# A change to a kernel

A Trainium2 kernel in raw Bass. Each change is traced through the code before it is run; then its result is given, and at the end why.

## The inputs

From the reference program:

~~~python
D_MODEL = 1024
BATCH = 1
SEQ = 1024
DEPTH = 1
CHUNK = 64
Q_BLOCK = 128
HEAD_DIM = 64
N_HEADS_FOX = 8
N_HEADS_DSA = 8
IDX_HEADS = 8
IDX_DIM = 64
TOPK_MAX = 256
ROPE_THETA = 10000.0
N_GROUPS = 4
EXPERTS_PER_GROUP = 8
N_EXPERTS = N_GROUPS * EXPERTS_PER_GROUP
TOP_K_INNER = 2
D_EXPERT = 512
EPS = 1e-6
W_FOX = N_HEADS_FOX * HEAD_DIM
W_DSA = N_HEADS_DSA * HEAD_DIM
IN_SPLITS = (W_FOX, W_FOX, W_FOX, N_HEADS_FOX,
             W_DSA, HEAD_DIM, HEAD_DIM,
             IDX_HEADS * IDX_DIM, IDX_DIM, IDX_HEADS,
             D_MODEL, D_MODEL)
IN_COLS = 3 * W_FOX + N_HEADS_FOX + W_DSA + 2 * HEAD_DIM + IDX_HEADS * IDX_DIM + IDX_DIM + IDX_HEADS + 2 * D_MODEL
POOL_WINDOWS = (2, 4, 8, 16)
POOL_GROUPS = len(POOL_WINDOWS)
POOL_WIDTH = D_MODEL // 2
POOL_GROUP_DIM = POOL_WIDTH // POOL_GROUPS
RNN_WIDTH = D_MODEL
RNN_HEADS = 16
RNN_HEAD_DIM = RNN_WIDTH // RNN_HEADS
RNN_CONV = 4
LRU_C = 8.0
D_FF = 3 * D_MODEL
FFN_CONV = 3
PLE_DIM = 256
N_BRANCH = 2
def setup_inputs(seed=0):
    out = dict(first_inputs(seed))
    for name, value in second_inputs(seed + 1).items():
        if name != "x":
            out[name + "_2"] = value
    return out
def setup_inputs(seed=0):
    import zlib
    import numpy as np
    out = dict(_drawn_inputs(seed))
    spreads = {}
    factors = {'norm1_g': 4.293,
     'b_gate': 8.0,
     'qn_fox': 8.0,
     'kn_fox': 8.0,
     'qn_dsa': 8.0,
     'kn_dsa': 8.0,
     'router_b_grp': 33.189,
     'router_b_exp': 30.842,
     'b_rg_gates_2': 21.748,
     'ffn_conv_b_2': 5.176,
     'g_ple_gate_2': 8.0,
     'g_ple_post_2': 3.818,
     'norm2_g': 3.838,
     'g_mix_pre_2': 2.877,
     'g_mix_post_2': 3.319,
     'pool_scale_2': 3.786,
     'g_ffn_post_2': 3.512}
    for name, (base, spread) in spreads.items():
        noise = np.random.default_rng([zlib.crc32(name.encode()), seed]).standard_normal(out[name].shape)
        drawn = base * np.exp(spread * noise) if base else spread * noise
        out[name] = __import__('jax').numpy.asarray(drawn.astype(out[name].dtype))
    for name, factor in factors.items():
        out[name] = (out[name] * factor).astype(out[name].dtype)
    return out
~~~

## The kernel

This version passes the check below. Parts that the changes do not touch are left out, as marked.

~~~python
from contextlib import ExitStack
import numpy as np
import concourse.bass as bass
from concourse import mybir
F32 = mybir.dt.float32
F32R = mybir.dt.float32r
BF16 = mybir.dt.bfloat16
I32 = mybir.dt.int32
ACT = mybir.ActivationFunctionType
ALU = mybir.AluOpType
AX = mybir.AxisListType
ds = bass.ds
P = 128
D = 1024
T = 1024
KD = D // P
NB = T // P
HALF = 512
# ... lines 19 to 26 left out
D_FF = 3072
# ... lines 28 to 39 left out
class Chain:
# ... lines 41 to 49 left out
    def enter(self, i, per):
        self.off, self.start, self.per = i * per, self.n, per
# ... lines 52 to 87 left out
def program(nc, A, out):
    alloc = nc.alloc_sbuf_tensor_at
    sems, suffix = {}, ""
    def S(name):
        if name not in sems:
            sems[name] = nc.alloc_semaphore(name=name + suffix)
        return sems[name]
# ... lines 95 to 104 left out
    o_bh, o_bl, o_c = o_b, o_b + 32768, o_b + 65536
    o_t = place(16384)
    wraw = alloc("wraw", [P, 2, KD, P], F32, offset=o_raw)
# ... lines 108 to 113 left out
    C = alloc("C", [P, KD, T], F32, offset=o_c)
    TT = alloc("TT", [P, 4, T], F32, offset=o_t)
    def small(name, shape, dt=F32):
        n = int(np.prod(shape[1:])) * (2 if dt == BF16 else 4)
        return alloc(name, shape, dt, offset=place((n + 31) // 32 * 32))
# ... lines 119 to 138 left out
    def vecd(name, j):
        return VEC[:, ds(j + VCOL[name], 1)]
# ... lines 141 to 239 left out
    pwh = alloc("pwh", [P, 4, P], F32R, offset=o_bh + 22528)
    pwl = alloc("pwl", [P, 4, P], F32R, offset=o_bh + 24576)
    Bl2 = alloc("Bl2", [P, 4, T], F32R, offset=o_bl + 16384)
    Cl = alloc("Cl", [P, KD, T], F32R, offset=o_c)
# ... lines 244 to 250 stand in the diff
    T4h = alloc("T4h", [P, 4, HALF], F32R, offset=o_bh + 16384)
# ... lines 252 to 260 stand in the diff
    upl = alloc("upl", [P, 2, KD, P], F32R, offset=o_bl + 8192)
    hidh = [alloc(f"hidh{i}", [P, T], F32R, offset=o_c + 24576 + 4096 * i) for i in range(2)]
    PR = alloc("PR", [P, NB, 256], F32, offset=o_bh)
# ... lines 264 to 269 left out
    acc = [nc.alloc_psum_tensor(f"acc{i}", [P, T], F32) for i in range(2)]
    XX = nc.alloc_psum_tensor("XX", [P, T], F32)
    X = [XX[:, i * HALF:(i + 1) * HALF] for i in range(2)]
    Y = nc.alloc_psum_tensor("Y", [P, T], F32)
# ... lines 274 to 283 left out
    hidTh = dram("hidTh", [D_FF, T])
    hidTl = dram("hidTl", [D_FF, T])
# ... lines 286 to 298 left out
    WUP = A["w_up_2"][0].rearrange("(k p) n -> p k n", p=P)
# ... lines 300 to 321 left out
    def product_run(pe, n0, n, ih, il, k=KD, k0=0):
        with pe.Fori(0, n // 2) as i:
# ... lines 324 to 327 left out
    def load(sp, n, r, src, k=KD, m=P, first=False, part=0):
        if not first:
            sp.wait_ge(w_lo, n - 1)
        sp.dma_start(wraw[:, r, 0:k, part:part + m], src).then_inc(w_land[r], 16)
    def load_run(sp, n0, n, src_of, k=KD):
        with sp.Fori(0, n // 2) as i:
            for r in range(2):
                load(sp, n0 + 2 * i + r, r, src_of(2 * i + r), k)
    def split(pool, n, r, land, k=KD, m=P, first=False, hi=whi, lo=wlo):
        ch = chain(pool, "pool")
# ... lines 338 to 340 left out
        ch(pool.tensor_tensor(hi[:, r, 0:k, 0:m], wraw[:, r, 0:k, 0:m], one[:, 0:1].unsqueeze(2).broadcast_to([P, k, m]),
                              ALU.mult))
        pool.tensor_tensor(lo[:, r, 0:k, 0:m], wraw[:, r, 0:k, 0:m], hi[:, r, 0:k, 0:m].bitcast(F32),
                           ALU.subtract).then_inc(w_lo, 1)
    def split_run(pool, n0, n, k=KD):
        ch = chain(pool, "pool")
        with pool.Fori(0, n // 2) as i:
            ch.enter(i, 2)
# ... lines 349 to 351 left out
    def product(pe, n, r, ih, il, k=KD, k0=0, m=P, free=None, ready=None, after=None, hi=whi, lo=wlo, arrived=None):
        hr = r if hi is whi else 0
        pe.wait_ge(w_lo, n + 1)
        if free is not None:
            pe.wait_ge(acc_free[r], free)
        for j in range(k):
            if arrived is not None and j % 2 == 0:
                pe.wait_ge(S(f"hid_in{arrived % 2}_{j // 2}"), 64 * (arrived // 2 + 1))
            if ready is not None:
                pe.wait_ge(ready[0], ready[1] + j + 1)
# ... lines 362 to 367 left out
            if after is not None and j < k - 1:
                after(j)
        last.then_inc(w_used, 1)
        if after is not None:
# ... lines 372 to 374 left out
    def ada_rows(dve, ch, total, rows, k, to=None, first=0):
        if k == first:
            ch(dve.tensor_scalar(total, rows, cact[:, 1, k:k + 1], None, ALU.mult))
        else:
            ch(dve.scalar_tensor_tensor(total if to is None else to, rows, cact[:, 1, k:k + 1], total, ALU.mult, ALU.add))
# ... lines 380 to 387 left out
        ch = chain(pool, "pool")
# ... lines 389 to 396 left out
        ch(pool.affine_select(out=causb[:], in_=causb[:], compare_op=ALU.is_ge, fill=NEG, base=0,
                              pattern=[[-1, P]], channel_multiplier=1))
        ch(pool.affine_select(out=strict[:], in_=strict[:], compare_op=ALU.is_gt, fill=0.0, base=0,
                              pattern=[[1, P]], channel_multiplier=-1))
# ... lines 401 to 427 left out
    def _(pe):
# ... lines 429 to 434 left out
        for m in range(KD):
            free = take(m % 2)
            if free is not None:
# ... lines 438 to 452 left out
        shift = [acc[1][:, 0:1]] + [XX[:, HALF * (m > 2) + m:HALF * (m > 2) + m + 1] for m in range(1, KD)]
# ... lines 454 to 456 left out
        for m in range(KD):
# ... lines 458 to 463 left out
            if m == 0:
                for h in range(2):
                    pe.matmul(XX[:, h * HALF:h * HALF + KD], ident[:], bs[:, 9, :], start=True, stop=False)
    @block.scalar
    def _(act):
        ch = chain(act, "act")
# ... lines 470 to 489 left out
    def _(dve):
        ch = chain(dve, "dve")
# ... lines 492 to 496 left out
        def rows(q, k):
            dve.wait_ge(S(f"ada_land{k}" if q else f"m_land{k}"), 16)
            end = k == SUMMED[q][-1]
            ada_rows(dve, ch, XX[:], adaraw[q][:, k, :], k, TT[:, 2 + q, :] if end else None, SUMMED[q][0])
# ... lines 501 to 555 left out
        ch = chain(act, "act")
        act.wait_ge(S(mean_done[0]), mean_done[1])
        ch(act.activation(r, Y[:], ACT.Ln, bias=eps[:]))
        ch(act.activation(r, r, ACT.Exp, scale=-0.5))
        act.sem_inc(S(tag + "_root"), 1)
    def newton_step(dve, ch, tag, r, t, to=None):
# ... lines 562 to 564 left out
        ch(dve.scalar_tensor_tensor(r if to is None else to, t, 1.5, r, ALU.add, ALU.mult))
    def tokens(h):
        return slice(h * HALF, (h + 1) * HALF)
    def product_half(pe, r, h, ih, il, done, ready=None, after=None, hi=whi, lo=wlo):
        for j in range(KD):
            if ready is not None:
                pe.wait_ge(ready[0], ready[1] + j + 1)
            o = acc[r][:, tokens(h)]
            pe.matmul(o, hi[:, r, j, :], ih[:, j, tokens(h)], start=(j == 0), stop=False)
            pe.matmul(o, hi[:, r, j, :], il[:, j, tokens(h)], start=False, stop=False)
            last = pe.matmul(o, lo[:, r, j, :], ih[:, j, tokens(h)], start=False, stop=(j == KD - 1))
            if after is not None and j < KD - 1:
                after(j)
        last.then_inc(done, 1)
        if after is not None:
            after(KD - 1)
    def mean_half(pe, h, squares, first, last, done):
        pe.matmul(Y[:, tokens(h)], meanD[:], squares[:, tokens(h)], start=first, stop=last).then_inc(done, 1)
    def root_half(act, tag, r, h, mean, done="_mean"):
        ch = chain(act, "act")
        act.wait_ge(S(tag + done), mean)
        ch(act.activation(r[:, tokens(h)], Y[:, tokens(h)], ACT.Ln, bias=eps[:]))
# ... lines 587 to 594 left out
    def high_half(act, tag, m, h, gain):
        act.activation(Ah[:, m, tokens(h)], C[:, m, tokens(h)], ACT.Copy, scale=gain(m)).then_inc(S(tag + "_hi"), 1)
# ... lines 597 to 642 left out
        ch = chain(dve, "dve")
# ... lines 644 to 827 left out
        ch = chain(act, "act")
# ... lines 829 to 954 left out
        ch = chain(dve, "dve")
# ... lines 956 to 982 left out
        z, e, l, t, fz, before = (FZ[:, k, :, :] for k in (0, 1, 2, 3, 4, 5))
# ... lines 984 to 1120 left out
    def _(pe):
# ... lines 1122 to 1154 left out
        def values(u):
            kind, j, b = units[u]
            pair = u // NB
            if u == 0:
                pe.wait_ge(S("q_normed"), 12)
            if pair and b % 4 == 0:
                pe.wait_ge(S("o_out"), 2 * (pair - 1) + b // 4 + 1)
            q = pair - 2
            if b == 0 and 0 <= q < 4:
                pe.wait_ge(S("o_out"), 2 * pair)
# ... lines 1165 to 1187 left out
        ch = chain(dve, "dve")
# ... lines 1189 to 1257 left out
        ch = chain(act, "act")
# ... lines 1259 to 1300 left out
        ch = chain(dve, "dve")
# ... lines 1302 to 1307 left out
    def _(sp):
# ... lines 1309 to 1312 left out
        def gate_pair(m, r):
            for g in range(2):
                sp.dma_start(TT[:, 2 * r + g, :], gates1[ds(m * P + g * D, P), :]).then_inc(S(f"gate_in{r}"), 16)
# ... lines 1316 to 1395 left out
        ch = chain(dve, "dve")
# ... lines 1397 to 1437 left out
    def _(act):
        ch = chain(act, "act")
# ... lines 1440 to 1449 left out
        for m in range(KD):
            if m:
                gained(m - 1)
            if m == KD - 1:
                act.wait_ge(S("shift_row_ps"), 1)
                act.wait_ge(w_used, N0["wout"] + 8)
                act.activation(SHROW[:], XX[:], ACT.Copy).then_inc(S("shift_row"), 1)
# ... lines 1457 to 1511 left out
        ch = chain(act, "act")
# ... lines 1513 to 1517 left out
        ch(act.activation(root2, root2, ACT.Exp, scale=-0.5))
# ... lines 1519 to 1540 left out
        ch = chain(pool, "pool")
# ... lines 1542 to 1548 left out
        ch = chain(dve, "dve")
# ... lines 1550 to 1599 left out
        upto, taken_by, after, before = (rNt[:, k, :] for k in range(4))
# ... lines 1601 to 1786 left out
    def _(act):
# ... lines 1788 to 1830 left out
        for j in range(2):
            act.wait_ge(w_land[j], landed[N0["pool"] + j])
            act.activation(whi[:, j, :, :], wraw[:, j, :, :], ACT.Copy).then_inc(S("pool_hi"), 1)
        result(end)
        act.wait_ge(w_land[0], landed[N0["pool"] + 2])
        act.activation(whi2[:, 0, :, :], wraw[:, 0, :, :], ACT.Copy).then_inc(S("pool_hi"), 1)
# ... lines 1837 to 1839 left out
    def _(dve):
# ... lines 1841 to 1854 left out
        def place(s):
            dve.wait_ge(S("ys_free"), s + 1)
            dve.tensor_copy(IDD[:], DST[:, ds(s, 1)]).then_inc(S("slot_dst"), 1)
# ... lines 1858 to 1865 left out
        def slot(s, first=False, last=False):
# ... lines 1867 to 1872 left out
            if not last:
                dve.wait_ge(S("xs_in"), s * 16 + 32)
                dve.tensor_copy(IDC[:], IDX[:, ds(s + 2, 1)]).then_inc(S("slot_rows"), 1)
# ... lines 1876 to 1887 left out
        def low_pool(j, hi, lo):
            dve.wait_ge(S("pool_hi"), j + 1)
            dve.tensor_tensor(lo, wraw[:, j % 2, :, :], hi.bitcast(F32), ALU.subtract).then_inc(w_lo, 1)
# ... lines 1891 to 1897 left out
        ch = chain(dve, "dve")
# ... lines 1899 to 1928 left out
    def _(sp):
        in2 = lambda c0: lambda j: W2[:, :, ds(j * P + c0, P)]
# ... lines 1931 to 1948 left out
        ch = chain(pool, "pool")
# ... lines 1950 to 1961 left out
    def _(pe):
# ... lines 1963 to 1978 left out
        for i in range(2 * KD):
            h, j = i // KD, i % KD
            pe.wait_ge(S("n3_lo"), i + 1)
            for r in range(2):
                o = acc[r][:, tokens(h)]
                pe.matmul(o, whi[:, r, j, :], Ah[:, j, tokens(h)], start=(j == 0), stop=False)
                pe.matmul(o, whi[:, r, j, :], Al[:, j, tokens(h)], start=False, stop=False)
                last = pe.matmul(o, wlo[:, r, j, :], Ah[:, j, tokens(h)], start=False, stop=(j == KD - 1))
# ... lines 1987 to 1996 left out
        ch = chain(act, "act")
# ... lines 1998 to 2016 left out
    def _(dve):
        ch = chain(dve, "dve")
# ... lines 2019 to 2021 left out
        for h in range(2):
            for m in range(KD + 1):
                if m < KD:
                    i = KD * h + m
                    dve.wait_ge(S("y_turned"), i + 1)
                    dve.scalar_tensor_tensor(C[:, m, tokens(h)], turn_banks[i % 4][:], MOD[:, 40 + m:41 + m],
                                             RG[:, m, tokens(h)], ALU.mult, ALU.add).then_inc(S("x2_done"), 1)
# ... lines 2029 to 2042 left out
    def _(pe):
        product_run(pe, N0["rx"], 8, Ah, Al)
        with pe.Fori(0, 8) as j:
# ... lines 2046 to 2060 left out
        def pooled_product(g):
# ... lines 2062 to 2064 left out
            for h in range(2):
                o = (Y, XX)[g % 2][:, h * HALF:(h + 1) * HALF]
# ... lines 2067 to 2078 left out
    def _(act):
        ch = chain(act, "act")
# ... lines 2081 to 2087 left out
        def gate_tile(j, r):
            act.wait_ge(S("gate_raw"), 2 * j + r + 1)
            ch(act.activation(TT[:, 2 + r, :], TT[:, 2 + r, :], ACT.Sigmoid))
            act.dma_start(gates2[ds(j * 2 * P + r * P, P), :], TT[:, 2 + r, :]).then_inc(S(f"gates2_st{r}"), 16)
# ... lines 2092 to 2113 left out
            act.sem_inc(S("mult"), 1)
# ... lines 2115 to 2117 left out
        with act.Fori(0, 7) as j:
            ch.enter(j, 11)
# ... lines 2120 to 2132 left out
    def _(dve):
        ch = chain(dve, "dve")
# ... lines 2135 to 2142 left out
        def pooled_unit(i):
# ... lines 2144 to 2146 left out
            step = i - (0, 3, 7, 12)[g]
            s = TT[:, g % 2, :]
            if step == 0:
                dve.wait_ge(S("u_out"), g + 1)
                ch(dve.tensor_tensor(UP[:, g, :], UP[:, g, :], R3, ALU.mult))
            elif step <= g + 1:
                widen(g, 2 ** (step - 1), (step - 1) % 2)
# ... lines 2154 to 2168 left out
        def low(j):
            weights = bdr[:, :, ds(j, 1), :].rearrange("p g a n -> p g (a n)")
# ... lines 2171 to 2198 left out
        def tile(j, last):
# ... lines 2200 to 2204 left out
            ch(dve.tensor_scalar(RZ, RZ, sp8[:, 0, ds(j, 1)], None, ALU.mult))
# ... lines 2206 to 2223 left out
        def pooled_out(g):
# ... lines 2225 to 2227 left out
            ch(dve.tensor_scalar(TT[:, 2, :], (Y, XX)[g % 2][:], vec("pool_scale_2", g), None, ALU.mult))
# ... lines 2229 to 2246 left out
            dve.wait_ge(S("lru_hi"), j + 1)
            ch(dve.tensor_tensor(Cl[:, j, :], C[:, j, :], Bh[:, j, :].bitcast(F32), ALU.subtract))
            dve.sem_inc(S("lru_lo"), 1)
    UP_PAIRS = D_FF // P
# ... lines 2251 to 2276 stand in the diff
        def weights(m):
            load(sp, 2 * m + N0["mix"], 0, WPO[:, :, ds(m * P, P)], k=4)
            load(sp, 2 * m + N0["mix"] + 1, 1, WRO[:, :, ds(m * P, P)])
        def gate_pair(m, r):
            for g in range(2):
                sp.dma_start(TT[:, 2 * r + g, :], gates2[ds(m * P + g * D, P), :]).then_inc(S(f"gate_in{r}"), 16)
# ... lines 2283 to 2289 left out
        with sp.Fori(1, 4) as i:
# ... lines 2291 to 2294 left out
        load_run(sp, N0["wo"], 4, lambda m: WO[:, :, ds(m * P, P)])
        sp.wait_ge(w_used, N0["mix"] + 16)
        for r in range(2):
            sp.dma_start(uraw_first[:, r, :, :], WUP[:, :, r * D_FF:r * D_FF + P]).then_inc(S("uraw_first"), 16)
        sp.wait_ge(S("x2T_st"), 16 * KD)
        sp.dma_start(RG[:], tiles(x2T)).then_inc(S("x2T_in"), 16)
        load_run(sp, N0["wo"] + 4, 4, lambda m: WO[:, :, ds(m * P + HALF, P)])
        for r in range(2):
            sp.wait_ge(w_lo, N0["wo"] + 7 + r)
            sp.dma_start(wraw[:, r, :, :], WUP[:, :, P + r * D_FF:P + r * D_FF + P]).then_inc(S("uraw_first"), 16)
    @block.gpsimd
    def _(pool):
        ch = chain(pool, "pool")
        with pool.Fori(0, 8) as i:
            ch.enter(i, 2)
# ... lines 2310 to 2313 left out
        def first_tile(r):
# ... lines 2315 to 2317 left out
            pool.sem_inc(S("u_first"), 1)
        pool.wait_ge(S("uraw_first"), 32)
        for m in range(4, 8):
            if m < 6:
                first_tile(m - 4)
# ... lines 2323 to 2329 stand in the diff
        fourth_sum(pool, 1, 1)
        last_low(pool, 1, 1)
        def sums(m, odd, land):
            pool.wait_ge(S(f"uraw{odd}"), land)
            first_sums(pool, m, odd)
            third_sum(pool, m, odd, US4)
            fourth_sum(pool, m, odd)
# ... lines 2337 to 2344 stand in the diff
        pe.wait_ge(S("n4_sq7"), h + 1)
        mean_half(pe, h, TT[:, 1, :], False, True, S("n4_mean"))
    @block.tensor
    def _(pe):
        pe.wait_ge(S("py_lo"), 4)
        product(pe, N0["mix"], 0, Bl, Bl2, 4, free=take(0))
        product(pe, N0["mix"] + 1, 1, Bh, Cl, free=take(1), ready=(S("lru_lo"), 0))
        with pe.Fori(0, 7) as m:
# ... lines 2353 to 2356 left out
        product(pe, N0["wo"], 0, Ah, Al, free=take(0), ready=(S("merged"), 0))
# ... lines 2358 to 2366 left out
        product_half(pe, 0, 1, Ah, Al, w_used, after=mean4)
# ... lines 2368 to 2370 left out
    def _(dve):
        ch = chain(dve, "dve")
        with dve.Fori(0, 4) as i:
            ch.enter(i, 8)
# ... lines 2375 to 2388 left out
    def _(act):
        ch = chain(act, "act")
        with act.Fori(0, 4) as i:
# ... lines 2392 to 2395 left out
    lo_tok, hi_tok = tokens(0), tokens(1)
    T_sum = (lambda k: C[:, 4 + k, hi_tok], lambda k: C[:, 4 + k, lo_tok], lambda k: C[:, k, lo_tok], lambda k: C[:, k, hi_tok])
    T_hi = (lambda k: T2h[:, k, :], lambda k: T4h[:, k, :], lambda k: Ah[:, k, hi_tok], lambda k: T3h[:, k, :])
    T_lo = (lambda k: T2l[:, k, :], lambda k: T4l[:, k, :], lambda k: Al[:, k, hi_tok], lambda k: T3l[:, k, :])
    X11 = (lambda k: Ah[:, k, lo_tok], lambda k: Al[:, k, lo_tok])
    X21 = (lambda k: Ah[:, 4 + k, lo_tok], lambda k: Al[:, 4 + k, lo_tok])
    X22 = (lambda k: Ah[:, 4 + k, hi_tok], lambda k: Al[:, 4 + k, hi_tok])
    XT2, XT4, XT1, XT3 = (tuple(f) for f in zip(T_hi, T_lo))
    UBANKS = [[X[0], X[1], Y[:, lo_tok], Y[:, hi_tok]],
# ... lines 2405 to 2411 stand in the diff
            act.wait_ge(S("std_used"), 2)
        else:
            act.wait_ge(S("u_used"), 7 * m - 7 + i + 1)
        if i in (1, 2, 3, 5):
            act.wait_ge(S("u_sums"), 4 * m + {2: 1, 1: 2, 3: 3, 5: 4}[i])
        act.activation(UWH[:, i, :, :], weight_source(i, uraw[odd], first), ACT.Copy).then_inc(S("u_hi"), 1)
    def weight_low(dve, m, i, odd, first=False):
        dve.wait_ge(S("u_hi"), 7 * m + i + 1)
        dve.tensor_tensor(UWL[:, i, :, :], weight_source(i, uraw[odd], first), UWH[:, i, :, :].bitcast(F32), ALU.subtract)\
           .then_inc(S("u_lo"), 1)
    def conv_first(act, n, p, stored):
        act.wait_ge(S("ug"), n + 1)
        act.wait_ge(S(f"hid_st{p}"), stored)
        act.activation(hidden(p), ug[:], ACT.Identity, bias=vecd("ffn_conv_b_2", n), scale=vecd("ffn_conv_w_2", n + 48))\
# ... lines 2426 to 2429 left out
    def hidden_high(act, n, p):
        act.wait_ge(S("hid"), n + 1)
        act.activation(hidh[p][:], hidden(p), ACT.Copy).then_inc(S("hid_hi"), 1)
    gain5 = lambda m: vec("g_ffn_pre_2", m)
    R4, R5 = TT[:, 2, :], TT[:, 3, :]
    @block.scalar
    def _(act):
        ch = chain(act, "act")
# ... lines 2438 to 2445 left out
        def sixth(h):
            if h == 0:
                act.wait_ge(S("wo_half"), 1)
                act.wait_ge(S("n4_sum"), 5)
                act.wait_ge(S("u_first"), 2)
            else:
                act.wait_ge(w_used, N0["wo"] + 7)
            act.activation(TT[:, 0, tokens(h)], acc[0][:, tokens(h)], ACT.Square).then_inc(S("n4_sq"), 1)
            ch(act.activation(C[:, 6, tokens(h)], acc[0][:, tokens(h)], ACT.Copy))
            if h == 1:
                act.sem_inc(acc_free[0], 1)
        def seventh(h):
# ... lines 2458 to 2462 left out
            act.activation(TT[:, 1, tokens(h)], acc[1][:, tokens(h)], ACT.Square).then_inc(S("n4_sq7"), 1)
            ch(act.activation(C[:, 7, tokens(h)], acc[1][:, tokens(h)], ACT.Copy))
# ... lines 2465 to 2467 left out
        def row5(h, m):
            x, t = RG[:, m, tokens(h)], tokens(h)
# ... lines 2470 to 2472 left out
                act.wait_ge(S("n5_sum"), KD * h + m - 1)
            act.activation(TT[:, m % 2, t], x, ACT.Square).then_inc(S("n5_sq"), 1)
            act.activation(C[:, m, t], x, ACT.Copy, scale=gain5(m)).then_inc(S("n5_scaled"), 1)
# ... lines 2476 to 2481 stand in the diff
        seventh(0)
        root_half(act, "n4", R4, 0, 2)
        sixth(1)
# ... lines 2485 to 2495 left out
        root_half(act, "n5", R5, 0, KD, "_sum")
        second_high(1)
        root_half(act, "n5", R5, 1, 2 * KD, "_sum")
        act.wait_ge(S("x3T_st0"), 16 * 4)
        for k in range(4):
            sum_high(0, k)
        act.wait_ge(S("x3T_st1"), 16 * 4)
        for k in range(4):
# ... lines 2504 to 2523 stand in the diff
            if land is not None:
                act.wait_ge(S(f"uraw{1 - p}"), land)
                weight_high(act, n + 1, 0, 1 - p)
            gelu(act, n, 1 - p)
            if land is not None:
                weight_high(act, n + 1, 1, 1 - p)
            hidden_high(act, n, 1 - p)
            if land is not None:
                for i in range(2, 7):
                    weight_high(act, n + 1, i, 1 - p)
        for i in range(4, 7):
            weight_high(act, 1, i, 1, True)
            if i == 4:
# ... lines 2537 to 2551 stand in the diff
        hidden_high(act, UP_PAIRS - 1, 0)
    @block.vector
    def _(dve):
        ch = chain(dve, "dve")
# ... lines 2556 to 2562 left out
        def seventh(h):
            dve.wait_ge(S("n4_sq"), 7 + h)
            ch(dve.tensor_tensor(TT[:, 2, tokens(h)], TT[:, 2, tokens(h)], TT[:, 0, tokens(h)], ALU.add))
            dve.sem_inc(S("n4_sum"), 1)
        def added(h, m):
            c, x = C[:, m, tokens(h)], RG[:, m, tokens(h)]
            ch(dve.scalar_tensor_tensor(c, c, vec("g_mix_post_2", m), R4[:, tokens(h)], ALU.mult, ALU.mult))
# ... lines 2570 to 2573 left out
        def t1(k):
            dve.wait_ge(S("n5_scaled"), KD + k + 1)
            dve.tensor_tensor(C[:, k, lo_tok], C[:, k, hi_tok], C[:, k, lo_tok], ALU.subtract).then_inc(S("t_sum"), 1)
        def t3(k):
            dve.wait_ge(S("n5_scaled"), KD + 4 + k + 1)
            dve.tensor_tensor(C[:, k, hi_tok], C[:, 4 + k, hi_tok], C[:, k, hi_tok], ALU.subtract).then_inc(S("t_sum"), 1)
        def t2(k):
            dve.wait_ge(S("t_sum"), k + 1)
            dve.tensor_tensor(C[:, 4 + k, hi_tok], C[:, 4 + k, hi_tok], C[:, k, lo_tok], ALU.subtract).then_inc(S("t_sum"), 1)
        def t4(k):
            dve.wait_ge(S("t_sum"), 8 + k + 1)
            dve.tensor_tensor(C[:, 4 + k, lo_tok], C[:, 4 + k, lo_tok], C[:, 4 + k, hi_tok], ALU.subtract).then_inc(S("t_sum"), 1)
        def sum_low(q, k):
            dve.wait_ge(S("t_hi"), 4 * q + k + 1)
            dve.tensor_tensor(T_lo[q](k), T_sum[q](k), T_hi[q](k).bitcast(F32), ALU.subtract).then_inc(S("t_lo"), 1)
        def second_low(r):
            dve.wait_ge(S("second_hi"), r + 1)
            dve.tensor_tensor(wlo[:, r, :, :], wraw[:, r, :, :], whi[:, r, :, :].bitcast(F32), ALU.subtract)\
               .then_inc(S("u_first"), 1)
# ... lines 2593 to 2616 left out
        newton_half(dve, ch, "n5", R5, R4, 0)
# ... lines 2618 to 2620 left out
        newton_half(dve, ch, "n5", R5, R4, 1)
        dve.sem_inc(S("n5_root_used"), 1)
        for k in range(4):
            t4(k)
            sum_low(0, k)
        for k in range(4):
            sum_low(1, k)
        R5h = [R5[:, lo_tok], R5[:, hi_tok]]
        dve.sem_inc(S("u_lo"), 6)
        dve.sem_inc(S("u_mid"), 3)
        for p in range(2):
            dve.sem_inc(S(f"hid_st{p}"), 32)
        def conv(n, p):
            g = hidden(p)
            dve.wait_ge(S("conv_first"), n + 1)
            for back in range(1, 3):
                ch(dve.scalar_tensor_tensor(g[:, back:], ug[:, 0:T - back], vecd("ffn_conv_w_2", n + 24 * (2 - back)),
# ... lines 2638 to 2645 stand in the diff
                dve.sem_inc(S("hid"), 1)
            if step == 2:
                dve.wait_ge(S("hid_hi"), n + 1)
                dve.tensor_tensor(hidden(p), hidden(p), hidh[p][:].bitcast(F32), ALU.subtract).then_inc(S("hid_lo"), 1)
        dve.wait_ge(S("t_lo"), 8)
# ... lines 2651 to 2735 stand in the diff
            if weights:
                weight_low(dve, n + 1, 4, 1 - p)
            result_12(n, p)
            if weights:
                weight_low(dve, n + 1, 5, 1 - p)
# ... lines 2741 to 2752 stand in the diff
    def hid_store(sp, n, p):
        sp.wait_ge(S("hid_lo"), n + 1)
        sp.dma_start(hidTh[ds(n * P, P), :], hidh[p][:].bitcast(F32)).then_inc(S(f"hid_st{p}"), 16)
        sp.dma_start(hidTl[ds(n * P, P), :], hidden(p)).then_inc(S(f"hid_st{p}"), 16)
# ... lines 2757 to 2763 left out
    LAST = 7 * BLOCKS
    @block.sync
    def _(sp):
        for m in range(KD):
# ... lines 2768 to 2779 stand in the diff
            sp.wait_ge(S("u_last_lo"), n + 1)
            raw(n + 2, p)
            hid_store(sp, n, 1 - p)
        for n in range(1, BLOCKS - 1):
            pair(n, n % 2)
        hid_store(sp, BLOCKS - 1, 0)
        sp.wait_ge(S("u_lo"), 6 * BLOCKS + 6)
        sp.wait_ge(S("u_last_lo"), BLOCKS + 1)
# ... lines 2788 to 2793 left out
        hid_store(sp, UP_PAIRS - 2, 1)
# ... lines 2795 to 2798 left out
    def _(pe):
        def part(i, bank, x, start, ready=None, after=None):
            for k in range(4):
                if ready is not None:
                    pe.wait_ge(S(ready[0]), ready[1] + k + 1)
                pe.matmul(bank, UWH[:, i, k, :], x[0](k), start=(start and k == 0), stop=False, skip_group_check=not start)
                pe.matmul(bank, UWH[:, i, k, :], x[1](k), start=False, stop=False, skip_group_check=not start)
                last = pe.matmul(bank, UWL[:, i, k, :], x[0](k), start=False, stop=(k == 3), skip_group_check=not start)
                if k == 3:
                    last.then_inc(S("u_used"), 1)
                if after is not None:
# ... lines 2810 to 2815 left out
        for h in range(2):
            for r in range(2):
                if h == 0:
                    pe.wait_ge(S("u_first"), r + 1)
# ... lines 2820 to 2842 stand in the diff
            part(1, b, XT2, True, ready[0])
            pe.wait_ge(S("u_lo"), 6 * n + 3)
            part(2, c, XT1, True, ready[2])
            pe.wait_ge(S("u_lo"), 6 * n + 4)
            part(3, d, XT3, True, ready[3])
            pe.wait_ge(S("u_lo"), 6 * n + 5)
            pe.wait_ge(S("u_p1"), n + 1)
            part(4, a, X21, False)
            pe.wait_ge(S("u_lo"), 6 * n + 6)
            pe.wait_ge(S("u_mid"), 3 * n + 2)
            part(5, c, X22, False)
            pe.wait_ge(S("u_last_lo"), n + 1)
# ... lines 2855 to 2863 stand in the diff
            for r in range(2):
                if part == 0:
                    pe.wait_ge(w_lo, n + r + 1)
                    pe.wait_ge(acc_free[r], take(r))
                for j in range(4 * part, 4 * part + 4):
                    if j % 2 == 0:
                        pe.wait_ge(S(f"hid_in0_{j // 2}"), 64)
                    for h in range(2):
                        o = acc[r][:, tokens(h)]
                        pe.matmul(o, whi[:, r, j, :], ih[:, j, tokens(h)], start=(j == 0), stop=False)
                        pe.matmul(o, whi[:, r, j, :], il[:, j, tokens(h)], start=False, stop=False)
                        last = pe.matmul(o, wlo[:, r, j, :], ih[:, j, tokens(h)], start=False, stop=(j == KD - 1))
                if part:
                    last.then_inc(w_used, 1)
    CH = D_FF // D
    p_banks = (XX, Y)
    for c in range(CH):
        n0 = N0[f"down{c}"]
        @block.sync
        def _(sp):
            for m in range(KD):
                if c or m >= 2:
                    load(sp, n0 + m, m % 2, WDN[:, c * KD:(c + 1) * KD, m * P:(m + 1) * P])
                if c == 0 and m == 2:
                    hid_store(sp, UP_PAIRS - 1, 0)
# ... lines 2889 to 2902 left out
            if c == CH - 1:
                for t in range(2):
                    sp.wait_ge(w_lo, N0["plep"] + t - 1)
                    sp.dma_start(wraw[:, t, :, :].rearrange("p (k m) n -> p k (m n)", k=2),
                                 WPP[:, :, t * HALF:(t + 1) * HALF]).then_inc(w_land[t], 16)
                load_run(sp, N0["pleg"], 8, lambda m: WPG[:, :, ds(m * P, P)])
# ... lines 2909 to 2914 left out
        def _(pe):
            hi, lo = ((Ah, Al), (Bh, Bl))[c % 2]
            if c == 0:
                pe.wait_ge(S("up_done"), BLOCKS)
# ... lines 2919 to 2932 left out
        def _(dve):
            ch = chain(dve, "dve")
            if c == 0:
                for m in range(KD):
                    if m == 6:
                        for p in range(2):
                            dve.wait_ge(S(f"hid_st{p}"), 32 + 32 * UP_PAIRS // 2)
# ... lines 2940 to 2942 left out
            elif c < CH - 1:
                with dve.Fori(0, 4) as i:
                    ch.enter(i, 2)
# ... lines 2946 to 2950 left out
                    ch.leave(4)
            else:
                for m in range(KD):
# ... lines 2954 to 2959 stand in the diff
                            dve.wait_ge(S("p_hi"), k + 1)
                            ch(dve.tensor_tensor(pTl[:, k, :], p_banks[k][:], pTh[:, k, :].bitcast(F32), ALU.subtract))
                            dve.sem_inc(S("p_lo"), 1)
# ... lines 2963 to 2982 left out
    def _(pe):
# ... lines 2984 to 3013 left out
        product(pe, N0["pleg"], 0, Bh, Bl, free=take(0), ready=(S("n7_lo"), 0), after=square_mean)
# ... lines 3015 to 3024 left out
        ch = chain(act, "act")
# ... lines 3026 to 3073 left out
    def _(dve):
        ch = chain(dve, "dve")
# ... lines 3076 to 3078 left out
        newton_step(dve, ch, "n6", R6, TT[:, 3, :], XX[:])
        dve.sem_inc(S("n6_root_used"), 1)
        dve.wait_ge(S("x3T_in"), 16 * KD)
        for m in range(KD + 1):
            if m < KD:
                ch(dve.scalar_tensor_tensor(C[:, m, :], C[:, m, :], vec("g_ffn_post_2", m), XX[:], ALU.mult, ALU.mult))
# ... lines 3085 to 3170 left out
~~~

## The check

Each version is built for the chip and then run in the instruction-level simulator with its race detector on. The run must end, and the outputs must be finite and agree with the reference within bounds. A version can fail by a data race, a semaphore race, a deadlock, NaN or inf, wrong values, a read of memory that it has not written, or a refusal by the build. The simulator fills memory that was never written with NaN and refuses most reads of bytes that still belong to an earlier tile.

## Change 1, to the kernel above

~~~diff
--- before.py
+++ after.py
@@ -244,7 +244,6 @@
     UWH = alloc("UWH", [P, 7, 4, P], F32R, offset=o_bl)
     UWL = alloc("UWL", [P, 7, 4, P], F32R, offset=o_bl + 14336)
     US = alloc("US", [P, 2, 4, P], F32, offset=o_bl + 28672)
-    uraw = [alloc("uraw0", [P, 2, KD, P], F32, offset=o_c + 8192), wraw]
     uraw_first = alloc("uraw_first", [P, 2, KD, P], F32, offset=o_c + 24576)
     T2h = alloc("T2h", [P, 4, HALF], F32R, offset=o_bh)
     T2l = alloc("T2l", [P, 4, HALF], F32R, offset=o_bh + 8192)
@@ -252,9 +251,10 @@
     T4l = alloc("T4l", [P, 4, HALF], F32R, offset=o_bh + 24576)
     T3h = alloc("T3h", [P, 4, HALF], F32R, offset=o_whi)
     T3l = alloc("T3l", [P, 4, HALF], F32R, offset=o_wlo)
-    ue = alloc("ue", [P, HALF], F32, offset=o_c)
-    uf = alloc("uf", [P, HALF], F32, offset=o_c + 2048)
-    up1 = [alloc("up10", [P, HALF], F32, offset=o_c + 4096), TT[:, 1, HALF:T]]
+    ue, US4, uf = C[:, 0, HALF:T], C[:, 1, HALF:T].rearrange("p (k n) -> p k n", k=4), C[:, 2, HALF:T]
+    up1 = [C[:, 3, HALF:T], TT[:, 1, HALF:T]]
+    uraw = [[C[:, q, 0:HALF].rearrange("p (k n) -> p k n", k=4) for q in range(4)],
+            [wraw[:, r, 4 * h:4 * h + 4, :] for r in range(2) for h in range(2)]]
     ug = alloc("ug", [P, T], F32, offset=o_c + 16384)
     uu = alloc("uu", [P, T], F32, offset=o_c + 20480)
     uph = alloc("uph", [P, 2, KD, P], F32R, offset=o_bl)
@@ -2251,26 +2251,23 @@
     BLOCKS = UP_PAIRS - 2
     US1, US2 = US[:, 0, :, :], US[:, 1, :, :]
     US3 = TT[:, 1, 0:HALF].rearrange("p (k n) -> p k n", k=4)
-    US4 = C[:, 1, HALF:T].rearrange("p (k n) -> p k n", k=4)
-    def quarters(raw):
-        return raw[:, 0, 0:4, :], raw[:, 0, 4:8, :], raw[:, 1, 0:4, :], raw[:, 1, 4:8, :]
     def first_sums(pool, m, odd):
-        a11, a12, a21, a22 = quarters(uraw[odd])
+        a11, a12, a21, a22 = uraw[odd]
         pool.wait_ge(S("u_lo"), 6 * m - 3)
         pool.tensor_tensor(US1, a21, a22, ALU.add).then_inc(S("u_sums"), 1)
         pool.wait_ge(S("u_sums"), 4 * m + 1)
         pool.tensor_tensor(US2, US1, a11, ALU.subtract).then_inc(S("u_sums"), 1)
     def third_sum(pool, m, odd, to):
-        a11, a12, a21, a22 = quarters(uraw[odd])
+        a11, a12, a21, a22 = uraw[odd]
         pool.wait_ge(S("u_lo"), 6 * m + 3 if to is US1 else 6 * m - 2)
         pool.tensor_tensor(to, a11, a21, ALU.subtract).then_inc(S("u_sums"), 1)
     def fourth_sum(pool, m, odd):
         pool.wait_ge(S("u_lo"), 6 * m)
         pool.wait_ge(S("u_sums"), 4 * m + 2)
-        pool.tensor_tensor(US3, quarters(uraw[odd])[1], US2, ALU.subtract).then_inc(S("u_sums"), 1)
+        pool.tensor_tensor(US3, uraw[odd][1], US2, ALU.subtract).then_inc(S("u_sums"), 1)
     def last_low(pool, m, odd):
         pool.wait_ge(S("u_hi"), 7 * m + 7)
-        pool.tensor_tensor(UWL[:, 6, :, :], quarters(uraw[odd])[3], UWH[:, 6, :, :].bitcast(F32), ALU.subtract)\
+        pool.tensor_tensor(UWL[:, 6, :, :], uraw[odd][3], UWH[:, 6, :, :].bitcast(F32), ALU.subtract)\
             .then_inc(S("u_last_lo"), 1)
     @block.sync
     def _(sp):
@@ -2323,7 +2320,7 @@
             split(pool, N0["wo"] + m, m % 2, landed[N0["wo"] + m])
         pool.sem_inc(S("u_sums"), 4)
         pool.sem_inc(S("u_last_lo"), 1)
-        pool.wait_ge(S("uraw1"), 32)
+        pool.wait_ge(S("uraw1"), 64)
         first_sums(pool, 1, 1)
         third_sum(pool, 1, 1, US1)
         pool.wait_ge(S("n5_sum"), 2 * KD)
@@ -2337,8 +2334,8 @@
             last_low(pool, m, odd)
         with pool.Fori(0, (BLOCKS - 2) // 2) as i:
             for r in range(2):
-                sums(2 * i + 2 + r, r, 32 * i + 32 + 32 * r)
-        sums(BLOCKS, 0, 32 * (BLOCKS // 2))
+                sums(2 * i + 2 + r, r, 64 * i + 64 + 64 * r)
+        sums(BLOCKS, 0, 64 * (BLOCKS // 2))
     def squares_mean(pe, h):
         pe.wait_ge(S("n4_sum"), 7 + h)
         mean_half(pe, h, TT[:, 2, :], True, False, S("n4_mean"))
@@ -2405,7 +2402,7 @@
               [acc[0][:, lo_tok], acc[0][:, hi_tok], acc[1][:, lo_tok], acc[1][:, hi_tok]]]
     hidden = lambda p: TT[:, 2 * p, :]
     def weight_source(i, raw, first):
-        a11, a12, a21, a22 = quarters(raw)
+        a11, a12, a21, a22 = raw
         return (a11, US2, US1, US1 if first else US4, a12, US3, a22)[i]
     def weight_high(act, m, i, odd, first=False):
         if first:
@@ -2476,6 +2473,11 @@
         def sum_high(q, k):
             act.wait_ge(S("t_sum"), (8, 12, 0, 4)[q] + k + 1)
             act.activation(T_hi[q](k), T_sum[q](k), ACT.Copy).then_inc(S("t_hi"), 1)
+        def plain_up(n, bank):
+            if n == 0:
+                act.wait_ge(S("t_lo"), 8)
+                act.wait_ge(S("std_used"), 2)
+            act.activation(uu[:], bank[:], ACT.Copy).then_inc(S("u_copied"), 1)
         def second_high(r):
             act.activation(whi[:, r, :, :], wraw[:, r, :, :], ACT.Copy).then_inc(S("second_hi"), 1)
         sixth(0)
@@ -2504,20 +2506,23 @@
             sum_high(1, k)
         act.sem_inc(S("u_hi"), 7)
         act.sem_inc(S("u_p1"), 1)
-        act.wait_ge(S("uraw1"), 32)
+        act.wait_ge(S("uraw1"), 64)
         weight_high(act, 1, 0, 1, True)
+        plain_up(0, acc[1])
         conv_first(act, 0, 1, 32)
+        act.wait_ge(S("std_used"), 3)
+        for k in range(4):
+            sum_high(2, k)
         weight_high(act, 1, 1, 1, True)
         weight_high(act, 1, 2, 1, True)
         gelu(act, 0, 1)
         weight_high(act, 1, 3, 1, True)
         act.wait_ge(S("u_used"), 7)
-        for q in (2, 3):
-            for k in range(4):
-                sum_high(q, k)
+        for k in range(4):
+            sum_high(3, k)
         def first_copy(n, p):
             act.wait_ge(S("u_used"), 7 * n + 1)
-            act.activation(up1[p][:], UBANKS[p][0], ACT.Copy).then_inc(S("u_p1"), 1)
+            act.activation(up1[p], UBANKS[p][0], ACT.Copy).then_inc(S("u_p1"), 1)
         def pair(n, p, land=None, stored=None):
             conv_first(act, n, 1 - p, stored)
             first_copy(n, p)
@@ -2537,15 +2542,17 @@
                 first_copy(1, 1)
         conv_first(act, 1, 0, 32)
         hidden_high(act, 0, 1)
+        act.wait_ge(S("hid"), 1)
+        plain_up(1, Y)
         gelu(act, 1, 0)
-        act.wait_ge(S("uraw0"), 32)
+        act.wait_ge(S("uraw0"), 64)
         weight_high(act, 2, 0, 0)
         hidden_high(act, 1, 0)
         for i in range(1, 7):
             weight_high(act, 2, i, 0)
         with act.Fori(0, (BLOCKS - 2) // 2) as i:
             for r in range(2):
-                pair(2 * i + 2 + r, r, 32 * i + 64, 32 * i + 64)
+                pair(2 * i + 2 + r, r, 64 * i + 128, 32 * i + 64)
         pair(BLOCKS, 0, None, 32 * (BLOCKS // 2) + 32)
         conv_first(act, UP_PAIRS - 1, 0, 32 * ((UP_PAIRS - 1) // 2) + 32)
         gelu(act, UP_PAIRS - 1, 0)
@@ -2638,8 +2645,6 @@
                                             g[:, back:], ALU.mult, ALU.add))
             dve.sem_inc(S("conv"), 1)
         def second_half(n, p, step):
-            if step == 0:
-                ch(dve.tensor_tensor(uu[:], uu[:], R5, ALU.mult))
             if step == 1:
                 dve.wait_ge(S("gelu"), n + 1)
                 ch(dve.tensor_tensor(hidden(p), hidden(p), uu[:], ALU.mult))
@@ -2651,85 +2656,84 @@
         dve.wait_ge(S("std_used"), 1)
         ch(dve.tensor_tensor(ug[:], acc[0][:], R5, ALU.mult))
         dve.sem_inc(S("ug"), 1)
-        dve.wait_ge(S("std_used"), 2)
-        ch(dve.tensor_tensor(uu[:], acc[1][:], R5, ALU.mult))
-        dve.sem_inc(S("up_done"), 1)
+        for k in range(4):
+            sum_low(2, k)
         weight_low(dve, 1, 0, 1, True)
         conv(0, 1)
         weight_low(dve, 1, 1, 1, True)
         weight_low(dve, 1, 2, 1, True)
+        dve.wait_ge(S("u_copied"), 1)
         second_half(0, 1, 1)
+        dve.sem_inc(S("up_done"), 1)
         weight_low(dve, 1, 3, 1, True)
-        for q in (2, 3):
-            for k in range(4):
-                sum_low(q, k)
+        for k in range(4):
+            sum_low(3, k)
         weight_low(dve, 1, 4, 1, True)
         weight_low(dve, 1, 5, 1, True)
         def result_e(n, p):
             dve.wait_ge(S("u_used"), 7 * n + 2)
             dve.wait_ge(S("u_p1"), n + 1)
-            dve.tensor_tensor(ue[:], up1[p][:], UBANKS[p][1], ALU.add).then_inc(S("u_mid"), 1)
+            dve.tensor_tensor(ue, up1[p], UBANKS[p][1], ALU.add).then_inc(S("u_mid"), 1)
         def result_f(n, p):
             dve.wait_ge(S("u_mid"), 3 * n + 1)
             dve.wait_ge(S("u_used"), 7 * n + 3)
-            dve.tensor_tensor(uf[:], UBANKS[p][2], ue[:], ALU.add).then_inc(S("u_mid"), 1)
+            dve.tensor_tensor(uf, UBANKS[p][2], ue, ALU.add).then_inc(S("u_mid"), 1)
         def result_22(n, p):
             dve.wait_ge(S("u_mid"), 3 * n + 2)
             dve.wait_ge(S("u_used"), 7 * n + 4)
-            dve.tensor_tensor(uu[:, hi_tok], UBANKS[p][3], uf[:], ALU.add).then_inc(S("u_mid"), 1)
+            dve.tensor_tensor(uu[:, hi_tok], UBANKS[p][3], uf, ALU.add).then_inc(S("u_mid"), 1)
         def result_11(n, p):
             dve.wait_ge(S("u_used"), 7 * n + 5)
             ch(dve.tensor_tensor(ug[:, lo_tok], UBANKS[p][0], R5h[0], ALU.mult))
         def result_12(n, p):
             dve.wait_ge(S("u_used"), 7 * n + 6)
-            ch(dve.tensor_tensor(ug[:, hi_tok], UBANKS[p][2], ue[:], ALU.add))
+            ch(dve.tensor_tensor(ug[:, hi_tok], UBANKS[p][2], ue, ALU.add))
         def scaled_12():
             ch(dve.tensor_tensor(ug[:, hi_tok], ug[:, hi_tok], R5h[1], ALU.mult))
             dve.sem_inc(S("ug"), 1)
         def result_21(n, p):
             dve.wait_ge(S("u_used"), 7 * n + 7)
-            ch(dve.tensor_tensor(uu[:, lo_tok], UBANKS[p][3], ue[:], ALU.add))
+            ch(dve.tensor_tensor(uu[:, lo_tok], UBANKS[p][3], ue, ALU.add))
             dve.sem_inc(S("up_done"), 1)
         dve.wait_ge(S("t_lo"), 16)
         result_e(1, 1)
+        result_f(1, 1)
         ch(dve.tensor_tensor(ug[:], XX[:], R5, ALU.mult))
         dve.sem_inc(S("ug"), 1)
-        result_f(1, 1)
-        ch(dve.tensor_tensor(uu[:], Y[:], R5, ALU.mult))
-        dve.sem_inc(S("up_done"), 1)
         dve.wait_ge(S("u_mid"), 3 + 2)
         dve.wait_ge(S("u_used"), 7 + 4)
-        dve.tensor_tensor(uf[:], UBANKS[1][3], uf[:], ALU.add).then_inc(S("u_mid"), 1)
+        dve.tensor_tensor(uf, UBANKS[1][3], uf, ALU.add).then_inc(S("u_mid"), 1)
         second_half(0, 1, 2)
+        weight_low(dve, 2, 0, 0)
         conv(1, 0)
-        weight_low(dve, 2, 0, 0)
+        dve.wait_ge(S("u_copied"), 2)
+        dve.sem_inc(S("up_done"), 1)
+        weight_low(dve, 2, 1, 0)
+        result_11(1, 1)
         second_half(1, 0, 1)
         dve.wait_ge(S("u_mid"), 3 + 3)
-        ch(dve.tensor_copy(uu[:, hi_tok], uf[:]))
-        for i in (1, 2):
-            weight_low(dve, 2, i, 0)
-        result_11(1, 1)
+        ch(dve.tensor_copy(uu[:, hi_tok], uf))
+        weight_low(dve, 2, 2, 0)
         weight_low(dve, 2, 3, 0)
-        weight_low(dve, 2, 4, 0)
         result_12(1, 1)
         scaled_12()
-        weight_low(dve, 2, 5, 0)
+        weight_low(dve, 2, 4, 0)
         result_21(1, 1)
         second_half(1, 0, 2)
+        weight_low(dve, 2, 5, 0)
         def pair(n, p, weights=True):
-            second_half(n, 1 - p, 0)
             conv(n, 1 - p)
-            result_e(n, p)
             if weights:
                 weight_low(dve, n + 1, 0, 1 - p)
-            result_f(n, p)
+            result_e(n, p)
             if weights:
                 weight_low(dve, n + 1, 1, 1 - p)
             second_half(n, 1 - p, 1)
+            result_f(n, p)
             if weights:
                 weight_low(dve, n + 1, 2, 1 - p)
+            second_half(n, 1 - p, 2)
             result_22(n, p)
-            second_half(n, 1 - p, 2)
             if weights:
                 weight_low(dve, n + 1, 3, 1 - p)
             result_11(n, p)
@@ -2741,12 +2745,11 @@
             scaled_12()
             result_21(n, p)
         with dve.Fori(0, (BLOCKS - 2) // 2) as i:
-            ch.enter(i, 16)
+            ch.enter(i, 14)
             for r in range(2):
                 pair(2 * i + 2 + r, r)
             ch.leave((BLOCKS - 2) // 2)
         pair(BLOCKS, 0, False)
-        second_half(UP_PAIRS - 1, 0, 0)
         conv(UP_PAIRS - 1, 0)
         for step in (1, 2):
             second_half(UP_PAIRS - 1, 0, step)
@@ -2768,12 +2771,13 @@
             sp.wait_ge(S("n4_added"), KD + m + 1)
             sp.dma_start(x3T[m * P:(m + 1) * P, :], RG[:, m, :]).then_inc(S(f"x3T_st{m // 4}"), 16)
         def raw(n, p):
-            for r in range(2):
-                sp.dma_start(uraw[p][:, r, :, :], WUP[:, :, ds((n + 1) * P + r * D_FF, P)]).then_inc(S(f"uraw{p}"), 16)
+            for q in range(4):
+                sp.dma_start(uraw[p][q], WUP[:, 4 * (q % 2):4 * (q % 2) + 4, ds((n + 1) * P + (q // 2) * D_FF, P)])\
+                  .then_inc(S(f"uraw{p}"), 16)
         sp.wait_ge(S("u_first"), 4)
         raw(1, 1)
         hid_store(sp, 0, 1)
-        sp.wait_ge(S("t_lo"), 16)
+        sp.wait_ge(S("t_lo"), 12)
         raw(2, 0)
         def pair(n, p):
             sp.wait_ge(S("u_lo"), 6 * n + 6)
@@ -2820,23 +2824,28 @@
                     pe.wait_ge(acc_free[r], taken[r])
                 product_half(pe, r, h, Ah, Al, S("std_used") if h else S("up_half"),
                              (S("n5_lo"), KD * h) if r == 0 else None, None if r else square_mean(h), uph, upl)
-        for r, bank in ((0, XX), (1, Y)):
-            pe.wait_ge(S("u_first"), r + 3)
-            if r:
-                pe.wait_ge(S("n5_root_used"), 1)
-            for j in range(KD):
-                for h in range(2):
-                    o = bank[:, tokens(h)]
+        for h in (1, 0):
+            for r, bank in ((0, XX), (1, Y)):
+                if h:
+                    pe.wait_ge(S("u_first"), r + 3)
+                    if r:
+                        pe.wait_ge(S("n5_root_used"), 1)
+                o = bank[:, tokens(h)]
+                for j in range(KD):
                     pe.matmul(o, whi[:, r, j, :], Ah[:, j, tokens(h)], start=(j == 0), stop=False)
                     pe.matmul(o, whi[:, r, j, :], Al[:, j, tokens(h)], start=False, stop=False)
                     last = pe.matmul(o, wlo[:, r, j, :], Ah[:, j, tokens(h)], start=False, stop=(j == KD - 1))
-            if r == 0:
+            if h:
                 last.then_inc(S("std_used"), 1)
             else:
                 last.then_inc(S("u_used"), 7)
         def pair(n, p, ready=(None, None, None, None)):
             a, b, c, d = UBANKS[p]
-            pe.wait_ge(S("up_done"), n)
+            if ready[0] is None:
+                pe.wait_ge(S("up_done"), n)
+            else:
+                pe.wait_ge(S("ug"), 1)
+                pe.wait_ge(S("u_copied"), 1)
             pe.wait_ge(S("u_lo"), 6 * n + 1)
             part(0, a, X11, True)
             pe.wait_ge(S("u_lo"), 6 * n + 2)
@@ -2855,9 +2864,9 @@
             pe.wait_ge(S("u_mid"), 3 * n + 3)
             part(6, d, XT4, False, ready[1])
         pair(1, 1, tuple(("t_lo", 4 * q) for q in range(4)))
-        with pe.Fori(0, (BLOCKS - 2) // 4) as i:
-            for r in range(4):
-                pair(4 * i + 2 + r, r % 2)
+        with pe.Fori(0, (BLOCKS - 2) // 2) as i:
+            for r in range(2):
+                pair(2 * i + 2 + r, r)
         pair(BLOCKS, 0)
     def product_two(pe, n, ih, il):
         for part in range(2):
@@ -2954,6 +2963,7 @@
                     dve.wait_ge(w_used, m + n0 + 1)
                     ch(dve.tensor_tensor(C[:, m, :], acc[m % 2][:], C[:, m, :], ALU.add))
                     dve.sem_inc(acc_free[m % 2], 1)
+                    ch(dve.tensor_tensor(C[:, m, :], C[:, m, :], R5, ALU.mult))
                     dve.sem_inc(S("down"), 1)
                     if m == 0:
                         for k in range(2):
~~~

### Trace

1. The hunks in order.
 - Aliases: `ue`, `US4`, `uf`, `up1[0]` become the upper halves of C rows 0 to 3. `uraw[0]` becomes four lower halves of those rows, and `uraw[1]` four views of `wraw`.
 - `quarters` goes; pool, ACT and SP use four-piece loads, so `uraw0`/`uraw1` count 64 per tile.
 - ACT gains `plain_up` (PSUM to `uu`, semaphore `u_copied`). `sum_high(2, k)` moves ahead of weights 1 to 3 and waits `std_used` 3.
 - DVE drops the R5 scaling of `uu`, moves `sum_low(2, k)`, reorders block 1 and `pair`, and sets the chain count to 14.
 - SP issues `raw(2, 0)` at `t_lo` 12.
 - PE runs XX/Y by half, with new waits in block 1; its Fori now unrolls two.
 - The last down chunk multiplies C by R5.

2. Bytes. C row k starts at `o_c + 4096k`. `uraw[0][q]` covers the first 2048 bytes of rows 0 to 3; `ue`, `US4`, `uf`, `up1[0]` cover the second 2048. `ug` is row 4, `uu` row 5, `hidh` rows 6 and 7. No two of these overlap.

3. Does `raw(2, 0)` overwrite sums still in use? T_sum[2] is `C[:, k, lo_tok]`, and its last reader is `sum_low(2, k)`, which brings `t_lo` to 12. `sp.wait_ge(S("t_lo"), 12)` closes that. The upper halves belong to T_sum[3]. `result_e(1, 1)` writes `ue` only after `dve.wait_ge(S("t_lo"), 16)`. Pool's first `US4` write needs `uraw0` 64, whose load follows `hid_store(sp, 0, 1)` and so `hid_lo` 1, which DVE gives after that same wait.

4. Load counts. Each tile gives 4 × 16 = 64. Pool trip 0 waits 64 for `uraw0`, then 128 for `uraw1`, since tiles 1 and 3 both use buffer 1. ACT's i = 0, r = 0 waits for `uraw1` 128 (tile 3); r = 1 waits for `uraw0` 128 (tile 4). These agree.

5. PE increments. Does `then_inc(S("u_used"), 7)` run twice? `if h:` is at 12 columns, outside the r loop at 12 columns but inside the h loop at 8. So h = 1 gives `std_used` 3 once, and h = 0 gives `u_used` 7 once. Block 1 still starts at 7.

6. `sum_high(2, k)` writes `Ah[:, k, hi_tok]` after `std_used` 3. Matmuls complete in program order, so every hi-half read of Ah is past, and the h = 0 matmuls read only the lo half. T3h lies over `whi`, and `sum_high(3, k)` still waits `u_used` 7. Both are ordered.

7. `plain_up(0, acc[1])` writes row 5. It waits `t_lo` 8, so both sums in rows 4 to 7 are consumed, and `std_used` 2, so acc[1] is complete. DVE reads acc[0] meanwhile, in other banks. PE block 1 reuses both after `ug` 1 and `u_copied` 1. ScalarE may read PSUM, so the operand is legal.

8. Block 1, ACT and DVE up to `sum_low(2, k)`. ACT's `conv_first(act, 0, 1, 32)` waits `ug` 1, given before `sum_low(2, k)`. ACT then produces `t_hi` 9 to 12, and DVE goes on. `weight_low(dve, 1, 0..2)` lets pool pass `u_lo` 9 for the third sum. There is no cycle here.

9. Next on DVE: `result_e(1, 1)` waits `u_used` 9 and `u_p1` 2 (1 seeded, 1 from `first_copy(1, 1)`). `result_f` waits `u_mid` 4 and `u_used` 10. Then `ug` reaches 2, the third result takes `u_mid` to 6, and `second_half(0, 1, 2)` waits `hid_hi` 1. ACT supplies that by `conv_first(act, 1, 0, 32)` then `hidden_high(act, 0, 1)`. This passes.

10. DVE's next instruction is `weight_low(dve, 2, 0, 0)`, now in front of `conv(1, 0)`. Its wait is `dve.wait_ge(S("u_hi"), 7 * m + i + 1)`, or 15. Increments so far: 7 seeded, plus seven from block 1, make 14. The fifteenth is `weight_high(act, 2, 0, 0)`.

11. Where is ACT? Its printed order is `conv_first(act, 1, 0, 32)`, `hidden_high(act, 0, 1)`, `wait_ge(S("hid"), 1)`, `plain_up(1, Y)`, `gelu(act, 1, 0)`, `wait_ge(S("uraw0"), 64)`, `weight_high(act, 2, 0, 0)`. The gelu must come first.

12. Can `gelu(act, 1, 0)` go without `conv(1, 0)`? Its body is left out. The printed convolution adds two taps into `hidden(p)` on DVE and ends with `dve.sem_inc(S("conv"), 1)`, and `second_half` waits `gelu` before multiplying that same buffer. Gelu works on the convolved row, and `conv` is the signal for it. Without such a wait the passing kernel would race on `hidden(0)`. So gelu for n = 1 needs the second convolution's increment, which is behind DVE's wait.

13. Could another increment give `u_hi` 15? The printed ones are the seed of 7 and `weight_high`. ACT's other block-2 weights follow gelu too, and the queue is in order. The cycle is DVE `weight_low(2, 0)` → ACT `weight_high(2, 0)` → ACT `gelu(1)` → DVE `conv(1)` → DVE `weight_low(2, 0)`. The old order had `conv(1, 0)` first and no cycle.

14. Does the steady `pair` have the same cycle? DVE does `conv(n, 1 - p)` before `weight_low(n + 1, 0)`, and ACT does `weight_high(n + 1, 0)` before gelu, so it does not. `result_f` after `second_half(n, 1 - p, 1)` delays only PE part 5; ACT reaches `hidden_high` without it. Chain calls per pair are 2 + 1 + 1 + 1 + 1 + 1 = 7, and 14 for two.

15. Arithmetic. Only the gate branch is convolved and put through gelu. The unscaled `uu` multiplies it token by token, and the down product mixes channels only, so a per-token R5 factor commutes. The multiply precedes `down`. Whether TT[:, 3, :] stays intact until then depends partly on left-out lines, but the run does not get that far.

16. PE's Fori covers 2 to BLOCKS − 1 with BLOCKS = 22: 10 trips of 2, the same 20 blocks as 5 trips of 4.

17. Weighing: the new aliases and counts checked are ordered by printed waits. The wait in step 10 lies on every schedule before the second convolution. The forecast is a deadlock between DVE and ACT at the start of block 2's weights; the one unseen link is gelu's wait on `conv`, forced by the data it reads.

Verdict before the run: it deadlocks (chance of passing: 4 in 100).

### Result

The version deadlocked.

~~~text
DeadlockException: Deadlock detected!
simulate(): machine quiescent with 10 timeline(s) still parked — deadlock:
  Core 0: DVE waits for ACT, ACT waits for DVE.
  The program has branches, so an instruction said to be still to come may never run.
  Core 0: DVE is stuck at I-16355 (TensorTensor, kernel.py:2417): u_hi_b2 (Sem172) is 14 and must be >= 15. ACT I-15868 (Activation, kernel.py:2414) would add 1, but comes 2 instructions after I-15865, where ACT is stuck; 20 more instructions would add to it.
  Core 0: ACT is stuck at I-15865 (Activation, kernel.py:2426): conv_b2 (Sem200) is 1 and must be >= 2. DVE I-16361 (EventSemaphore, just before kernel.py:2417) would add 1, but comes 3 instructions after I-16355, where DVE is stuck; 4 more instructions would add to it.
  Core 0: PE is stuck at I-20009 (FusedRegOps, just before kernel.py:2808): up_done_b2 (Sem209) is 1 and must be >= 2. DVE I-16363 (EventSemaphore, just before kernel.py:2417) would add 1, but comes 4 instructions after I-16355, where DVE is stuck; 4 more instructions would add to it.
  Core 0: PL is stuck at I-14943 (TensorTensor, kernel.py:2270): u_hi_b2 (Sem172) is 14 and must be >=
~~~

## Trying a fix

Steps 10 to 13 found it: `u_hi` 14 against 15, `conv` 1 against 2. A second cycle waits behind: `weight_low(dve, 2, 1, 0)` needs `u_hi` 16, behind `hidden_high(act, 1, 0)`, which needs `hid` 2. ACT must supply both weights earlier, as its steady `pair` does.

~~~diff
--- before.py
+++ after.py
@@ -2545,9 +2545,10 @@
         act.wait_ge(S("hid"), 1)
         plain_up(1, Y)
-        gelu(act, 1, 0)
         act.wait_ge(S("uraw0"), 64)
         weight_high(act, 2, 0, 0)
+        gelu(act, 1, 0)
+        weight_high(act, 2, 1, 0)
         hidden_high(act, 1, 0)
-        for i in range(1, 7):
+        for i in range(2, 7):
             weight_high(act, 2, i, 0)
         with act.Fori(0, (BLOCKS - 2) // 2) as i:
~~~

ACT now gives `u_hi` 15 before gelu and 16 before `hidden_high`, so both DVE waits clear. The new early wait, `uraw0` 64, needs `hid_lo` 1 and `t_lo` 12, both given before `weight_low(dve, 2, 0, 0)`. The weights need `u_used` 8 and 9 and `u_sums` 10, and PE had finished block 1. No count changes. The main risk is a fault the deadlock hid, above all whether R5 survives until the last down chunk. Chance of passing: 80 in 100.

The patched version passed the check.

The patched version passed; it was not run on a chip. It cures the fault: `weight_high(act, 2, 0, 0)` now comes before `gelu(act, 1, 0)`, and `weight_high(act, 2, 1, 0)` before `hidden_high(act, 1, 0)`, so DVE keeps the changed order and no part of the change is given up. The cost is that `gelu(act, 1, 0)` also waits for the `uraw0` load. The pass shows R5 good enough for the outputs. No run tested the `weight_high(act, 2, 1, 0)` move alone, so the second cycle rests on the code.

## Why change 1 failed

An in-order engine cannot wait on an increment whose producer depends on that engine's own later instruction. The order comes from the code. Before the change, `conv(1, 0)` and `second_half(1, 0, 1)` stood ahead of the first and second block-2 low parts on DVE, which kept both cycles open. The Trainium skill's tensor-engine page calls ACT and DVE strict FIFO, and its page on debugging hangs lists unsatisfiable waits, so a chip would hang too (not run).

The trace in hindsight. The forecast of a deadlock was right, by the reported cause. Steps 10 to 13 decided it.

Step 14 is false in "delays only PE part 5". `result_22` waits `u_mid` 3n + 2, and part 6 waits 3n + 3, so part 6 is delayed as well; no cycle follows from that.

The trace stopped at the first cycle and missed the next, between `weight_low(dve, 2, 1, 0)` and `hidden_high(act, 1, 0)`.

Step 12 inferred gelu's wait from left-out lines; the message confirms it with `conv_b2`. Step 15 left the life of `R5` partly open. The failing run did not reach that point; the patched version did, and its outputs agreed with the reference.

To carry over. When instructions are reordered on one engine, as in a peeled first iteration here, list each wait that now stands before an increment it used to follow. Set it beside the producer's place on the other engine's in-order queue, and continue past the first cycle to the next pair. A sound steady loop does not prove its hand-written prologue sound.
